# A change to a kernel

A Trainium2 kernel in Tile. Each change is traced through the code before it is run; then its result is given, and at the end why.

## The inputs

From the reference program:

~~~python
D_MODEL = 1024
BATCH = 1
SEQ = 512
DEPTH = 2
GRID_W = 64
CTX_LEN = 256
D_CONV = 512
CONV_K = 31
D_SSD = 512
SSD_HEADDIM = 64
SSD_HEADS = D_SSD // SSD_HEADDIM
SSD_GROUPS = 2
SSD_STATE = 128
SSD_CONV_K = 5
SSD_CHUNK = 128
D_BC = SSD_GROUPS * SSD_STATE
D_XBC = D_SSD + 2 * D_BC
D_MIX = D_CONV + D_SSD
D_IN = 2 * D_CONV + D_SSD + D_XBC + 2 * SSD_HEADS
MOE_GROUPS = 4
MOE_PER_GROUP = 4
N_EXPERTS = MOE_GROUPS * MOE_PER_GROUP
MOE_TOPK = 2
EXPERT_FF = 256
RMS_EPS = 1e-6
LN_EPS = 1e-5
kernel_name = "hymba_conformer_ssd_hmoe_prefix_dit"
_drawn_inputs = setup_inputs
def setup_inputs(seed: int = 0) -> dict:
    key = jax.random.key(seed)
    ks = iter(jax.random.split(key, 40))
    f32 = jnp.float32
    def nrm(shape, scale):
        return scale * jax.random.normal(next(ks), shape, f32)
    def gain(shape):
        return 1.0 + nrm(shape, 0.02)
    dt0 = jnp.exp(jax.random.uniform(next(ks), (DEPTH, 2, SSD_HEADS), f32,
                                     math.log(1e-3), math.log(1e-1)))
    return {
        "x": nrm((BATCH, SEQ, D_MODEL), 1.0),
        "c": nrm((BATCH, D_MODEL), 1.0),
        "ctx": nrm((BATCH, CTX_LEN, D_MODEL), 1.0),
        "c_ctx": nrm((D_MODEL,), 1.0),
        "w_ada": nrm((DEPTH, D_MODEL, 6 * D_MODEL), 0.5 * D_MODEL ** -0.5),
        "b_ada": nrm((DEPTH, 6 * D_MODEL), 0.02),
        "g_mix": gain((DEPTH, D_MODEL)),
        "g_ffn": gain((DEPTH, D_MODEL)),
        "w_in": nrm((DEPTH, D_MODEL, D_IN), D_MODEL ** -0.5),
        "conv_w": nrm((DEPTH, CONV_K, D_CONV), CONV_K ** -0.5),
        "conv_b": nrm((DEPTH, D_CONV), 0.02),
        "conv_ln_g": gain((DEPTH, D_CONV)),
        "conv_ln_b": nrm((DEPTH, D_CONV), 0.02),
        "ssd_conv_w": nrm((DEPTH, SSD_CONV_K, D_XBC), SSD_CONV_K ** -0.5),
        "ssd_conv_b": nrm((DEPTH, D_XBC), 0.02),
        "dt_bias": dt0 + jnp.log(-jnp.expm1(-dt0)),
        "a_log": jnp.log(jax.random.uniform(next(ks), (DEPTH, 2, SSD_HEADS), f32, 1.0, 16.0)),
        "d_skip": gain((DEPTH, SSD_HEADS)),
        "ssd_norm_g": gain((DEPTH, D_SSD)),
        "w_out": nrm((DEPTH, D_MIX, D_MODEL), D_MIX ** -0.5),
        "w_router_group": nrm((DEPTH, D_MODEL, MOE_GROUPS), D_MODEL ** -0.5),
        "b_router_group": nrm((DEPTH, MOE_GROUPS), 0.01),
        "w_router_expert": nrm((DEPTH, D_MODEL, N_EXPERTS), D_MODEL ** -0.5),
        "b_router_expert": nrm((DEPTH, N_EXPERTS), 0.01),
        "w_gate": nrm((DEPTH, N_EXPERTS, D_MODEL, EXPERT_FF), D_MODEL ** -0.5),
        "w_up": nrm((DEPTH, N_EXPERTS, D_MODEL, EXPERT_FF), D_MODEL ** -0.5),
        "w_down": nrm((DEPTH, N_EXPERTS, EXPERT_FF, D_MODEL), EXPERT_FF ** -0.5),
        "g_final": gain((D_MODEL,)),
    }
def setup_inputs(seed=0):
    import zlib
    import numpy as np
    out = dict(_drawn_inputs(seed))
    spreads = {}
    factors = {'ctx': 3.786,
     'c_ctx': 3.158,
     'g_mix': 3.989,
     'g_ffn': 3.431,
     'conv_b': 4.487,
     'conv_ln_g': 7.657,
     'conv_ln_b': 6.524,
     'ssd_conv_b': 4.738,
     'd_skip': 64.0,
     'ssd_norm_g': 6.37,
     'b_router_group': 8.0,
     'b_router_expert': 8.0,
     'g_final': 9.855}
    for name, (base, spread) in spreads.items():
        noise = np.random.default_rng([zlib.crc32(name.encode()), seed]).standard_normal(out[name].shape)
        drawn = base * np.exp(spread * noise) if base else spread * noise
        out[name] = jnp.asarray(drawn.astype(out[name].dtype))
    for name, factor in factors.items():
        out[name] = (out[name] * factor).astype(out[name].dtype)
    return out
~~~

## The kernel

This version passes the check below. Parts that the changes do not touch are left out, as marked.

~~~python
from contextlib import ExitStack, contextmanager
import concourse.bass as bass
import concourse.tile as tile
from concourse import mybir
from concourse.bass import ds
from concourse._compat import with_exitstack
F32 = mybir.dt.float32
F32R = mybir.dt.float32r
BF = mybir.dt.bfloat16
I32 = mybir.dt.int32
AF = mybir.ActivationFunctionType
OP = mybir.AluOpType
AX = mybir.AxisListType
PSUM = bass.MemoryType.PSUM
DRAM = bass.MemoryType.DRAM
P = 128
D = 1024
NL, NX = 512, 256
NT = NL + NX
K8 = 8
NE = 16
NH = 8
RMS_EPS = 1e-6
LN_EPS = 1e-5
NS = 3
CAPS = (([128] * NS, [208, 176, 160, 160, 144, 128, 112, 96, 96, 80, 80, 64, 48]),
        ([96] * NS, [160, 128, 112, 112, 96, 80, 80, 72, 72, 48, 48, 40, 40]))
ON_POOL = (2,)
MAXOV = (12, 11)
def bcast(src, offset, ap):
    return bass.AP(tensor=src.tensor, offset=src.offset + offset, ap=ap)
# ... lines 32 to 47 left out
def hybrid_kernel(ctx: ExitStack, tc: tile.TileContext, x, c, ctxt, c_ctx, w_ada, b_ada, g_mix, g_ffn,
# ... lines 49 to 53 left out
    V, G, S, T = nc.vector, nc.gpsimd, nc.scalar, nc.tensor
    const = ctx.enter_context(tc.tile_pool(name="const", bufs=1))
    main = ctx.enter_context(tc.tile_pool(name="main", bufs=1))
    sml = ctx.enter_context(tc.tile_pool(name="sml", bufs=2))
    psum = ctx.enter_context(tc.tile_pool(name="psum", bufs=2, space=PSUM))
    dram = ctx.enter_context(tc.tile_pool(name="dram", bufs=1, space=DRAM))
    @contextmanager
    def behind(*inss):
        with ExitStack() as st:
            for ins in inss:
                st.enter_context(tc.issue_after(ins.ins))
            yield
    def mm_tile():
        return psum.tile([P, 1024], F32, name="mm")
    def tp_tile():
        return psum.tile([P, 512], F32, name="tp")
    def sm_tile():
        return psum.tile([P, 512], F32, name="sm")
    def chunk(src, i):
        return src[i * P:(i + 1) * P, :].rearrange("p (s f) -> p s f", s=2)
    def halves(t):
        return t.rearrange("p (s f) -> p s f", s=2)
    def load_x():
        t = main.tile([P, 2, 6, 512], F32, name="bigA")
        for src, c0, c1 in ((x, 0, 4), (ctxt, 4, 6)):
            for h in range(2):
                nc.sync.dma_start(out=t[:, h, c0:c1, :],
                                  in_=src[0].rearrange("(c p) (s f) -> s p c f", p=P, s=2)[h])
        return t
    start_stack = ExitStack()
    startp = start_stack.enter_context(tc.tile_pool(name="startp", bufs=1))
    crow = startp.tile([16, P], F32, name="crow")
    nc.sync.dma_start(out=crow[0:8, :], in_=c[0].rearrange("(k p) -> k p", p=P))
    nc.sync.dma_start(out=crow[8:16, :], in_=c_ctx.rearrange("(k p) -> k p", p=P))
    X = load_x()
    ones = const.tile([P, P], F32, name="ones")
    V.memset(ones, 1.0)
    inv512 = const.tile([P, P], F32, name="inv512")
    V.memset(inv512, 1.0 / 512.0)
    def tri(name, pat, cm, op, dt=F32):
        t = const.tile([P, P], dt, name=name)
        G.affine_select(out=t, in_=ones, pattern=[[pat, P]], compare_op=op, fill=0.0, base=0,
                        channel_multiplier=cm)
        return t
    ident = tri("ident", 1, -1, OP.is_equal)
    LE = tri("LE", 1, -1, OP.is_ge)
    GE = tri("GE", -1, 1, OP.is_ge)
    GT = tri("GT", -1, 1, OP.is_gt)
    LT = tri("LT", 1, -1, OP.is_gt)
    LEm, GEm = [const.tile([P, P], F32, name=n) for n in ("LEm", "GEm")]
    for dst, src in ((LEm, LE), (GEm, GE)):
        V.tensor_scalar(dst, src, src[:, 63:64], None, op0=OP.subtract)
    LTb = const.tile([P, P], BF, name="LTb")
    V.tensor_copy(LTb, LT)
    onesb = const.tile([P, P], BF, name="onesb")
    V.memset(onesb, 1.0)
    sel8 = const.tile([P, 4, 2], F32, name="sel8")
    G.affine_select(out=sel8, in_=ones[:, 0:8].rearrange("p (j s) -> p j s", s=2),
                    pattern=[[-32, 4], [-1, 2]], compare_op=OP.is_equal, fill=0.0, base=0,
                    channel_multiplier=1)
    selsum = const.tile([P, 20], F32, name="selsum")
    tmp4 = startp.tile([P, 4, 20], F32, name="tmp4")
    G.affine_select(out=tmp4, in_=ones[:, 0:80].rearrange("p (j s) -> p j s", s=20),
                    pattern=[[-32, 4], [-1, 20]], compare_op=OP.is_equal, fill=0.0, base=0,
                    channel_multiplier=1)
    V.tensor_reduce(selsum, tmp4.rearrange("p j s -> p s j"), axis=AX.X, op=OP.add)
    iota128 = const.tile([P, P], F32, name="iota128")
    G.iota(iota128, pattern=[[1, P]], base=0, channel_multiplier=0, allow_small_or_imprecise_dtypes=True)
    tokid = const.tile([P, 2, 6], F32, name="tokid")
    G.iota(tokid[:, 0], pattern=[[0, 6]], base=0, channel_multiplier=1, allow_small_or_imprecise_dtypes=True)
    G.iota(tokid[:, 1], pattern=[[1, 6]], base=0, channel_multiplier=0, allow_small_or_imprecise_dtypes=True)
    zrow = const.tile([P, 8], F32, name="zrow")
    V.memset(zrow, 0.0)
    w4 = const.tile([P, 4], F32, name="w4")
    for j in range(4):
        G.memset(w4[:, j:j + 1], float(8 >> j))
    exp0 = const.tile([P, 1], F32, name="exp0")
    S.activation(exp0, zrow[:, 0:1], AF.Exp)
    lg = const.tile([P, 6, 20], F32, name="lg")
    mhalf = const.tile([P, 8], F32, name="mhalf")
    V.memset(mhalf, -0.5)
    def columns(rows, n, name, pool=const):
        ps = sm_tile()
        T.transpose(ps[:, :n], rows, ident[:n, :n])
        t = pool.tile([P, n], F32, name=name)
        V.tensor_copy(t, ps[:, :n])
        return t
    ccol = columns(crow, 16, "ccol", startp)
    csil = startp.tile([P, 16], F32, name="csil")
    S.activation(csil, ccol, AF.Silu)
    cstat = const.tile([P, K8, 16, 2], F32, name="cstat")
    V.tensor_copy(cstat, csil.rearrange("p (s k) -> p k s", s=2)[:, :, None, :].to_broadcast([P, K8, 16, 2]))
    start_stack.close()
    dtb = const.tile([P, 2, 16], F32, name="dtb")
    alog = const.tile([P, 2, 16], F32, name="alog")
    dsk = const.tile([P, 2, 8], F32, name="dsk")
    rb = const.tile([P, 2, 2, 20], F32, name="rb")
    wr = const.tile([P, 2, K8, 32], F32, name="wr")
    pcol = const.tile([P, 120], F32, name="pcol")
    cwcol = [const.tile([P, 124], F32, name=f"cwcol{l}") for l in range(2)]
    av = const.tile([P, 2, 16], F32, name="av")
    block0, capv, rowsh = [const.tile([P, 2, 16], F32, name=n) for n in ("block0", "capv", "rowsh")]
# ... lines 156 to 161 left out
    def params():
        prow = main.tile([120, P], F32, name="t4", bufs=8)
# ... lines 164 to 166 left out
        cwrow = main.tile([124, 2, P], F32, name="t4", bufs=8)
# ... lines 168 to 179 left out
        for rows, dst in ((prow, pcol), (cwrow[:, 0], cwcol[0]), (cwrow[:, 1], cwcol[1])):
# ... lines 181 to 188 left out
    def ada_steps(l, t):
        bt = main.tile([P, 512], F32, name="ad", bufs=3)
        nc.sync.dma_start(out=bt, in_=bcast(b_ada, l * 6144 + t * 2048, [[512, 4], [0, 32], [1, 512]]))
        gm = None
        if t != 1:
            gm = main.tile([P, 512], F32, name="ad", bufs=3)
# ... lines 195 to 200 left out
        for k in range(K8):
            w = main.tile([P, 2048], F32, name="wraw", bufs=3)
# ... lines 203 to 212 left out
        if t < 2:
# ... lines 214 to 217 left out
            at = const.tile([P, 4, 4, 2], F32, name="adaT")
# ... lines 219 to 227 left out
        if t > 0:
            ad = dram.tile([P, 512], F32, name=f"ada{l}{t}")
# ... lines 230 to 233 left out
    def ada_fill(n):
        while n and queue:
            if next(queue[0], "end") == "end":
                queue.pop(0)
            else:
                n -= 1
    def shift1(l, k, s):
        return adaT[l][:, k % 4, k // 4, s:s + 1]
    def gain1(l, k, s):
        return adaT[l][:, k % 4, 2 + k // 4, s:s + 1]
    def row_bcast(l, *which, tile=None):
        r = main.tile([P, 2, 2, 512], F32, name="wraw", bufs=3) if tile is None else tile
        for i, (t, jj, s) in enumerate(which):
            nc.sync.dma_start(out=r[:, i], in_=bcast(adad[l, t], (64 * jj + s) * 512,
                                                     [[0, P], [32 * 512, 2], [1, 512]]))
        return [r[:, i] for i in range(len(which))]
    def rstd_of(ss, n, width, eps):
        ms = sml.tile([P, 8], F32, name="ms")
        V.tensor_scalar(ms[:, :n], ss[:, :n], 1.0 / width, eps, op0=OP.mult, op1=OP.add)
        r = sml.tile([P, 8], F32, name="rstd")
        G.tensor_tensor(r[:, :n], ms[:, :n], mhalf[:, :n], op=OP.pow)
        return r
    streams = ((0, 4, 0, NL, 0), (4, 6, NL, NT, 1))
    def sumsq(src, ss, i):
        junk = main.tile([P, D], F32, name="t4", bufs=8)
        S.activation(halves(junk), src, AF.Square, accum_out=ss[:, i:i + 1])
    def big(q, dt=F32R):
        ts = (main.tile([P, K8, NL], dt, name=f"HL{q}"), main.tile([P, K8, NX], dt, name=f"HC{q}"))
        return lambda k, a, b: ts[0][:, k, a:b] if a < NL else ts[1][:, k, a - NL:b - NL]
    def modulate(src, n, hi, lo, scale, bias, mode):
        t = main.tile([P, 512], F32, name="ad", bufs=3)
        if mode == 0:
            V.tensor_scalar(t[:, :n], src, scale, bias, op0=OP.mult, op1=OP.add)
        else:
            S.activation(t[:, :n], src, AF.Identity, scale=scale, bias=bias)
        S.copy(hi, t[:, :n])
        (G if mode == 2 else V).tensor_sub(lo, t[:, :n], hi)
    def xcol(X, i, k):
        return X[:, k // 4, i, (k % 4) * P:(k % 4 + 1) * P]
    def norm_in(X, begin):
        ss = sml.tile([P, 8], F32, name="ss")
        for c0, c1, t0, t1, s in streams:
# ... lines 276 to 280 left out
        st = ExitStack()
        raw = st.enter_context(tc.tile_pool(name="rawp", bufs=1)).tile([P, K8, NT], F32, name="raw")
        for c0, c1, t0, t1, s in streams:
# ... lines 284 to 292 left out
        hh, hl = big(0), big(1)
# ... lines 294 to 299 left out
    def norm_pair(h, i0, combine):
        dg = []
        for i in (i0, i0 + 1):
            junk = combine(i)
            ss = sml.tile([P, 8], F32, name="ss")
            S.activation(halves(junk), X[:, :, i, :], AF.Square, accum_out=ss[:, 0:1])
            r = rstd_of(ss, 1, D, RMS_EPS)
            d = main.tile([P, P], F32, name="diag", bufs=2)
# ... lines 308 to 310 left out
        for k in range(0, K8, 2):
# ... lines 312 to 319 left out
            t = main.tile([P, 512], F32, name="ad", bufs=3)
# ... lines 321 to 325 left out
    def load_w(src, c0, n, extra=None):
# ... lines 327 to 329 left out
        for k0 in range(0, K8, kper):
            t = main.tile([P, kper, w], F32, name="wp", bufs=2)
# ... lines 332 to 338 left out
    def split_w(raw, eng):
        parts = []
        kper = K8 // len(raw)
        for t in raw:
            hi = main.tile([P, kper, t.shape[2]], F32R, name="t4", bufs=8)
            lo = main.tile([P, kper, t.shape[2]], F32R, name="t4", bufs=8)
            S.copy(hi, t)
            eng.tensor_sub(lo, t, hi)
            parts.append((hi, lo))
        return [(lambda k, a, b, q=q: parts[k // kper][q][:, k % kper, a:b]) for q in range(2)]
    def weights(reqs, eng, first=()):
        raw = [load_w(*reqs[0])]
        nxt = None
        for i in range(len(reqs)):
            cur = nxt if nxt is not None else split_w(raw.pop(0), (*first, eng)[0])
            nxt = None
            if i + 1 < len(reqs):
                raw.append(load_w(*reqs[i + 1]))
                nxt = split_w(raw.pop(0), (*first[i + 1:], eng)[0])
            yield cur
    def mm3(dst, k, lh, ll, rh, rl):
        T.matmul(dst, lh, rh, start=(k == 0), stop=False)
        T.matmul(dst, lh, rl, start=False, stop=False)
        T.matmul(dst, ll, rh, start=False, stop=(k == K8 - 1))
    cts = (4, 5, 0, 1, 2, 3, 6, 7)
    def in_weights(l):
        wi = w_in[l]
        reqs = []
        for i in range(4):
            reqs += [(wi, 512 + P * i, P), (wi, P * i, P)]
        reqs += [(wi, 1024, 256, 2560)]
        reqs += [(wi, 1536 + P * ct, P) for ct in cts]
        reqs += [(wi, 1280, 256)]
        return weights(reqs, G, (V, V, V, V) if l else ())
    slotc = const.tile([P, 2, 6], I32, name="slotc")
    for l in range(2):
        last = l == 1
        stream = nxt_stream if last else in_weights(0)
        first = []
        if l == 0:
            hh, hl = norm_in(X, lambda: first.append(next(stream)))
            queue.extend(ada_steps(*lt) for lt in ((0, 1), (0, 2), (1, 0)))
        else:
            first.append(nxt_first)
            hh, hl = h1 = big(0), big(1)
            for i0 in (0, 2):
                norm_pair(h1, i0, combine)
            moe_stack.close()
            queue.extend(ada_steps(*lt) for lt in ((1, 1), (1, 2)))
        mix_stack = ExitStack()
        mixp = mix_stack.enter_context(tc.tile_pool(name=f"mix{l}", bufs=1, reuse_waits="tile"))
        def vtile():
            t = mixp.tile([P, 4, NT], F32, name="v")
            return [t[:, i] for i in range(4)]
        vt = vtile()
        for n, b in (("Y", 3), ("t2", 2)):
            mixp.tile([P, 512], F32, name=n, bufs=b)
        dtr, dts, dA, ncum = [mixp.tile([P, 2, 6, 8], F32, name=n) for n in ("dtr", "dts", "dA", "ncum")]
        ex = mixp.tile([P, 3, 2, 6, 8], F32, name="ex")
        BT = mixp.tile([P, 2, NT], F32, name="BT")
        CT = mixp.tile([P, 2, NT], F32, name="CT")
        def proj_T(wh, wl, full):
            ps = mm_tile()
            for k in range(K8):
                for t0, t1 in ((0, NL), (NL, NT))[:2 if full else 1]:
                    mm3(ps[:, t0:t1], k, wh(k, 0, P), wl(k, 0, P),
                        hh(k, t0, t1), hl(k, t0, t1))
            return ps
        ng = NL if last else NT
        for i in range(4):
            wh, wl = first.pop() if first else next(stream)
            ps = proj_T(wh, wl, not last)
            S.activation(vt[i][:, :ng], ps[:, :ng], AF.Sigmoid)
            ada_fill(1)
            wh, wl = next(stream)
            ps = proj_T(wh, wl, not last)
            V.tensor_mul(vt[i][:, :ng], ps[:, :ng], vt[i][:, :ng])
            if last and i == 2:
                norm_pair(h1, 4, combine)
            ada_fill(2)
        xz = main.tile([P, 2, 6, 512], F32, name="bigA")
        xs, zs = xz[:, 0], xz[:, 1]
        def z_chunk(half, i, wh, wl):
            n = 272 if half == 0 else 256
            only_dt = last and i >= 4
            if only_dt and half == 1:
                return
            a = 256 if only_dt else 0
            ps = mm_tile() if half else tp_tile()
            for k in range(K8):
                mm3(ps[:, a:n], k, hh(k, i * P, (i + 1) * P), hl(k, i * P, (i + 1) * P),
                    wh(k, a, n), wl(k, a, n))
            if half:
                V.tensor_copy(zs[:, i, 256:512], ps[:, 0:256])
            elif not only_dt:
                S.activation(zs[:, i, 0:256], ps[:, 0:256], AF.Silu)
            if half == 0:
                V.tensor_add(dtr[:, :, i, :], ps[:, 256:272].rearrange("p (d h) -> p d h", d=2),
                             dtb[:, l].rearrange("p (d h) -> p d h", d=2))
        wh, wl = next(stream)
        for i in range(6):
            z_chunk(0, i, wh, wl)
        ada_fill(3)
        nch = 6
        f96 = lambda t: t.rearrange("p d c h -> p (d c h)")
        spt = main.tile([P, 512], F32, name="ad", bufs=3)
        u, den, s2, hn = [spt[:, 96 * j:96 * j + 96] for j in range(4)]
        V.tensor_scalar(den, f96(dtr), -1.0, None, op0=OP.mult)
        V.tensor_tensor(den, den, f96(dtr), op=OP.min)
        S.activation(u, den, AF.Exp)
        V.tensor_scalar(den, u, 2.0, None, op0=OP.add)
# ... lines 450 to 457 left out
        V.scalar_tensor_tensor(f96(dts), f96(dtr), 0.0, hn, op0=OP.max, op1=OP.add)
        V.tensor_mul(dA, dts, av[:, l].rearrange("p (d h) -> p d h", d=2)[:, :, None, :].to_broadcast([P, 2, 6, 8]))
        cumd = dram.tile([96, P], F32, name=f"cumd{l}")
        def decays():
# ... lines 462 to 471 left out
            cumT = main.tile([P, 512], F32, name="ad", bufs=3)
            V.tensor_scalar(cumT[0:96, 0:P], pt[0:96, 0:P], -1.0, None, op0=OP.mult)
            nc.sync.dma_start(out=cumd, in_=cumT[0:96, 0:P])
        def t2_tile():
            return mixp.tile([P, 512], F32, name="t2", bufs=2)
        def hbc(t, d, c, n):
            return t[:, d, c, :, None].to_broadcast([P, NH, n])
        def hview(t):
            return t.rearrange("p (h q) -> p h q", h=NH)
        def xbc_tile(ct):
            wh, wl = next(stream)
            full = not (last and ct >= 6)
            ps = proj_T(wh, wl, full)
            xpt = main.tile([P, 776], F32, name="t4", bufs=8)
            for a, b in ((0, 2), (514, 518), (774, 776)):
                G.memset(xpt[:, a:b], 0.0)
            S.copy(xpt[:, 2:514], ps[:, 0:512])
            n = 512
            if full:
                S.copy(xpt[:, 518:774], ps[:, 512:768])
                n = 772
            xa = main.tile([P, 772], F32, name="t4", bufs=8)
            for tap in range(5):
                col = pcol[:, 40 + (l * 5 + tap) * 8 + ct:41 + (l * 5 + tap) * 8 + ct]
                if tap == 0:
                    V.tensor_scalar(xa[:, :n], xpt[:, 0:n], col, None, op0=OP.mult)
                else:
                    V.scalar_tensor_tensor(xa[:, :n], xpt[:, tap:tap + n], col, xa[:, :n],
                                           op0=OP.mult, op1=OP.add)
            bcol = pcol[:, 24 + l * 8 + ct:25 + l * 8 + ct]
            segs = ((0, 512, 0), (512, 768, 516))[:2 if full else 1]
            for t0, t1, a0 in segs:
                if ct < 4:
                    dst = xa[:, a0:a0 + t1 - t0]
                elif ct < 6:
                    dst = BT[:, ct - 4, t0:t1]
                else:
                    dst = CT[:, ct - 6, t0:t1]
                S.activation(dst, xa[:, a0:a0 + t1 - t0], AF.Silu, bias=bcol)
                if ct < 4:
                    pt = tp_tile()
                    nch = (t1 - t0) // P
                    for q in range(nch):
                        T.transpose(pt[:, q * P:(q + 1) * P], dst[:, q * P:(q + 1) * P], ident)
                    c0 = t0 // P
                    S.copy(xs[:, c0:c0 + nch, ct * P:(ct + 1) * P],
                           pt[:, :nch * P].rearrange("p (c f) -> p c f", f=P))
        for n, ct in enumerate(cts[:6]):
            xbc_tile(ct)
            if n == 3:
                decays()
            ada_fill(1 + ct % 2)
        def rest():
            for ct in cts[6:]:
                xbc_tile(ct)
                yield
            wh, wl = next(stream)
            for i in range(6):
                z_chunk(1, i, wh, wl)
                if i % 2:
                    yield
            n = 4 if last else 6
            S.activation(zs[:, :n, 256:512], zs[:, :n, 256:512], AF.Silu)
            yield
        ada_fill(99)
        left = rest()
        def fill(n):
            for _ in range(n):
                next(left, None)
        def tapc(k, ct):
            return cwcol[l][:, k * 4 + ct:k * 4 + ct + 1]
        acc = mixp.tile([P, 4, NT], F32, name="acc")
        def conv_lat(ct, eng):
            src, dst = vt[ct], acc[:, ct]
            eng.tensor_scalar(dst[:, :NL], src[:, :NL], tapc(15, ct), None, op0=OP.mult)
            s3 = src[:, :NL].rearrange("p (r w) -> p r w", w=64)
            d3 = dst[:, :NL].rearrange("p (r w) -> p r w", w=64)
            for k in range(31):
                o = k - 15
# ... lines 551 to 561 left out
        def conv_ctx(ct, eng):
            src, dst = vt[ct], acc[:, ct]
            eng.tensor_scalar(dst[:, NL:NT], src[:, NL:NT], tapc(15, ct), None, op0=OP.mult)
            for k in range(31):
                o = k - 15
                if o == 0:
                    continue
                a0, a1 = NL + max(0, -o), NT - max(0, o)
                eng.scalar_tensor_tensor(dst[:, a0:a1], src[:, a0 + o:a1 + o], tapc(k, ct), dst[:, a0:a1],
                                         op0=OP.mult, op1=OP.add)
        def conv_ctx2(ct):
# ... lines 573 to 575 left out
            for k in range(31):
# ... lines 577 to 580 left out
                t = mixp.tile([P, 512], F32, name="Y", bufs=3).rearrange("p (c t) -> p c t", c=2)
# ... lines 582 to 587 left out
        for ct in range(4):
# ... lines 589 to 627 left out
        sng = main.tile([P, 512], F32, name="ad", bufs=3)
        nc.sync.dma_start(out=sng, in_=bcast(ssd_norm_g, l * 512, [[0, P], [1, 512]]))
        Sb, Sa, Sc = [main.tile([P, 4, 512], F32, name="wraw", bufs=3) for _ in range(3)]
        St = {4: [Sa[:, 0], Sa[:, 1]], 5: [Sa[:, 2], Sa[:, 3]], 1: [Sb[:, 0], Sb[:, 1]],
              2: [Sb[:, 2], Sb[:, 3]], 0: [Sc[:, 0], None], 3: [None, Sc[:, 1]]}
        v4 = lambda t: t.rearrange("p d (h q) -> p d h q", h=NH)
        both = lambda t, c, n: t[:, :, c, :, None].to_broadcast([P, 2, NH, n])
        for c in (4, 5, 0, 3, 1, 2):
            xw = main.tile([P, 2, 512], F32, name="t4", bufs=8)
            G.tensor_mul(v4(xw), hview(xs[:, c, :])[:, None].to_broadcast([P, 2, NH, 64]), both(ex[:, 1], c, 64))
            pt = tp_tile()
            for g in range(2):
# ... lines 640 to 642 left out
            for d in range(2):
# ... lines 644 to 646 left out
                for g in range(2):
                    T.matmul(ps[:, g * 256:(g + 1) * 256], Bt[:, g * P:(g + 1) * P],
                             xw[:, d, g * 256:(g + 1) * 256], start=True, stop=True)
                S.copy(St[c][d], ps)
        fill(1)
        chain = ((4, 5, 0, 1, 2), (5, 4, 3, 2, 1))
        for i in range(1, 5):
            for d in range(2):
                c0, c1 = chain[d][i - 1], chain[d][i]
                t = mixp.tile([P, 512], F32, name="Y", bufs=3)
                V.tensor_mul(hview(t), hview(St[c0][d]), hbc(ex[:, 2], d, c1, 64))
                (G if d else V).tensor_add(St[c1][d], St[c1][d], t)
        ln_fill()
        fill(1)
        ln_fill()
        fill(99)
        prev = ({5: 4, 0: 5, 1: 0, 2: 1, 3: 2}, {4: 5, 3: 4, 2: 3, 1: 2, 0: 1})
        def prep(c):
            for d in range(2):
                e = E[c % 2][d]
                nc.sync.dma_start(out=e.rearrange("p h q -> p (h q)"),
                                  in_=bcast(cumd, (d * 48 + c * 8) * P, [[0, P], [1, NH * P]]))
                G.affine_select(out=e, in_=e, pattern=[[0, NH], [(1, -1)[d], P]],
                                compare_op=OP.is_ge, fill=-1e30, base=0, channel_multiplier=(-1, 1)[d])
                for h in range(NH):
                    S.activation(e[:, h, :], e[:, h, :], AF.Exp, bias=ncum[:, d, c, h:h + 1])
        def scores(c):
            pq = sm_tile()
            for g in range(2):
                T.matmul(pq[:, g * P:(g + 1) * P], BT[:, g, c * P:(c + 1) * P], CT[:, g, c * P:(c + 1) * P],
                         start=True, stop=True)
            dirs = [d for d in range(2) if c in prev[d]]
            pf = mm_tile()
            for d in dirs:
                H = St[prev[d][c]][d]
                for g in range(2):
                    T.matmul(pf[:, d * 512 + g * 256:d * 512 + (g + 1) * 256], CT[:, g, c * P:(c + 1) * P],
                             H[:, g * 256:(g + 1) * 256], start=True, stop=True)
            for d in range(2):
                e = E[c % 2][d].rearrange("p (g h) q -> p g h q", g=2)
                V.tensor_mul(e, e, pq[:, :256].rearrange("p (g q) -> p g q", g=2)[:, :, None, :].to_broadcast([P, 2, 4, P]))
            G.tensor_mul(v4(xdt), hview(xs[:, c, :])[:, None].to_broadcast([P, 2, NH, 64]), both(dts, c, 64))
            Y = mixp.tile([P, 512], F32, name="Y", bufs=3)
            G.tensor_mul(hview(Y), hview(xs[:, c, :]), dsk[:, l, :, None].to_broadcast([P, NH, 64]))
            for i, d in enumerate(dirs):
                t = t2_tile()
                V.tensor_mul(hview(t), hview(pf[:, d * 512:(d + 1) * 512]), hbc(ex[:, 0], d, c, 64))
                (V if i else G).tensor_add(Y, Y, t)
            return Y
        def inside(c, Y):
            pyT = sm_tile()
            for h in range(0, NH, 2):
                for d in range(2):
                    for j in range(2):
                        T.matmul(pyT[64 * j:64 * j + 64, h * 64:h * 64 + P], xdt[:, d, (h + j) * 64:(h + j + 1) * 64],
                                 E[c % 2][d][:, h + j, :], start=(d == 0), stop=(d == 1))
            yT = t2_tile()
            S.copy(yT, pyT)
            py = tp_tile()
            for f in range(4):
                T.transpose(py[:, f * P:(f + 1) * P], yT[:, f * P:(f + 1) * P], ident)
            V.tensor_add(Y, Y, py)
            V.tensor_mul(Y, Y, zs[:, c, :])
            ss = sml.tile([P, 8], F32, name="ss")
            S.activation(yT, Y, AF.Square, accum_out=ss[:, 0:1])
            r = rstd_of(ss, 1, 512.0, RMS_EPS)
            V.scalar_tensor_tensor(Y, Y, r[:, 0:1], sng, op0=OP.mult, op1=OP.mult)
        def turn_y(c, Y):
            pt = tp_tile()
            for f in range(4):
                T.transpose(pt[:, f * P:(f + 1) * P], Y[:, f * P:(f + 1) * P], ident)
            p3 = pt.rearrange("p (f t) -> p f t", f=4)
            ks = slice(4, 8)
            S.copy(mh(ks, c * P, (c + 1) * P), p3)
            V.tensor_sub(ml(ks, c * P, (c + 1) * P), p3, mh(ks, c * P, (c + 1) * P))
        for _ in ln:
            pass
        mh, ml = big(0), big(1)
        act_streams = streams[:1 if last else 2]
        def out_weights(n4):
            raw, hi, lo = [], [], []
            if n4 == 2:
                t2 = main.tile([P, 2, 4, 256], F32R, name="wraw", bufs=3)
            for h in range(2):
                raw.append(main.tile([P, 4, 256], F32, name="wp", bufs=2))
                nc.sync.dma_start(out=raw[h], in_=w_out[l][512 * h:512 * h + 512, 256 * n4:256 * n4 + 256]
                                  .rearrange("(k p) n -> p k n", p=P))
            for h in range(2):
                if n4 == 2:
                    hi.append(t2[:, h])
                    t = mixp.tile([P, 2, NT], F32R, name=("BT", "CT")[h])
                    lo.append(t.rearrange("p a b -> p (a b)")[:, :1024].rearrange("p (k n) -> p k n", k=4))
                else:
                    hi.append(main.tile([P, 4, 256], F32R, name="t4", bufs=8))
                    lo.append(main.tile([P, 4, 256], F32R, name="t4", bufs=8))
                S.copy(hi[h], raw[h])
                (V if n4 == 0 else G).tensor_sub(lo[h], raw[h], hi[h])
            return [(lambda k, a, b, t=t: t[k // 4][:, k % 4, a:b]) for t in (hi, lo)]
        def residual(i):
            src = (chunk(xsave, i) if last else chunk(x[0], i)) if i < 4 else chunk(ctxt[0], i - 4)
            nc.sync.dma_start(out=X1[:, :, i, :], in_=src)
        def out_proj(n4, w, i0):
            wh, wl = w
            cs = slice(256 * (n4 % 2), 256 * (n4 % 2) + 256)
            ps = mm_tile()[:, 0:512]
            for i in range(i0, i0 + 2):
                d = ps[:, (i - i0) * 256:(i - i0 + 1) * 256]
                for k in range(K8):
                    mm3(d, k, mh(k, i * P, (i + 1) * P), ml(k, i * P, (i + 1) * P), wh(k, 0, 256), wl(k, 0, 256))
            t = main.tile([P, 2, 256], F32, name="ad", bufs=3)
            V.tensor_mul(t, ps.rearrange("p (c f) -> p c f", c=2),
                         rows[i0 // 4][:, n4 // 2, None, cs].to_broadcast([P, 2, 256]))
            xc = X1[:, n4 // 2, i0:i0 + 2, cs]
            V.tensor_add(xc, xc, t)
        X1 = xz
        order = tuple(range(ng // P))
        K3 = mixp.tile([P, 3, NH, P], F32, name="v")
        E = ((K3[:, 0], K3[:, 1]), (K3[:, 2], Sc[:, 2:4].rearrange("p a (h q) -> p (a h) q", q=P)))
        def split_conv(cts):
            for ct in cts:
                for t0, t1 in ((0, NL), (NL, NT))[:1 if last else 2]:
                    S.copy(mh(ct, t0, t1), acc[:, ct, t0:t1])
                    (V if ct % 2 else G).tensor_sub(ml(ct, t0, t1), acc[:, ct, t0:t1], mh(ct, t0, t1))
        prep(0)
        split_conv(range(4))
        acc2 = mixp.tile([P, 3, 2, 512], F32, name="acc")
        xdt = acc2[:, 0]
        rows = row_bcast(l, *[(1, 0, st[4]) for st in act_streams], tile=acc2[:, 1:3])
        ws, units, Ys = {}, [], {}
        for c in order:
            Ys[c] = scores(c)
            if c < order[-1]:
                prep(c + 1)
            if units:
                out_proj(*units.pop(0))
            if c:
                turn_y(c - 1, Ys[c - 1])
                residual(c - 1)
            inside(c, Ys[c])
            if c < 2 or c == 4:
                ws[min(c, 2)] = out_weights(min(c, 2))
            if c and c % 2 == 0:
                units += [(n4, ws[n4], c - 2) for n4 in range(2)]
        turn_y(c, Ys[c])
        residual(c)
        for n4 in range(2, 4):
            if n4 not in ws:
                ws[n4] = out_weights(n4)
        for u in units + [(n4, ws[n4], c - 1) for n4 in range(2)]:
            out_proj(*u)
        nchk = 4 if last else 6
        ntok = nchk * P
        h2d = dram.tile([ntok, D], F32, name=f"h2d{l}")
        mods = [row_bcast(l, (2, 0, st[4]), (1, 1, st[4])) for st in act_streams]
        hTs = [main.tile([P, 4, 256], F32, name="t4", bufs=8) for _ in range(2)]
        class Pair:
            def __init__(self, i0):
                self.i0, (self.gr, self.sr) = i0, mods[i0 // 4]
                if (nchk - i0) % 4:
                    x = [main.tile([P, D], F32, name="wp", bufs=2) for _ in range(2)]
                    self.x = [(t[:, 0:512], t[:, 512:1024]) for t in x]
                else:
                    self.x = [[mixp.tile([P, 512], F32, name=n, bufs=b) for _ in range(2)] for n, b in (("t2", 2), ("Y", 3))]
                self.ss = sml.tile([P, 2, 3], F32, name="ss3")
                self.pg = None
            def scale(self, n):
                h, f0, f1 = ((0, 0, 512), (1, 0, 256), (1, 256, 512))[n]
                for j, x in enumerate(self.x):
                    xc = X1[:, h, self.i0 + j, f0:f1]
                    V.tensor_mul(x[h][:, f0:f1], xc, self.gr[:, h, f0:f1])
                    junk = main.tile([P, 512], F32, name="ad", bufs=3)
                    S.activation(junk[:, f0:f1], xc, AF.Square, accum_out=self.ss[:, j, n:n + 1])
            def norm(self):
                ms = sml.tile([P, 2], F32, name="ms2")
                V.tensor_reduce(ms, self.ss, axis=AX.X, op=OP.add)
                self.r = rstd_of(ms, 2, D, RMS_EPS)
            def store(self):
                for j, x in enumerate(self.x):
                    i = self.i0 + j
                    for h in range(2):
                        V.scalar_tensor_tensor(x[h], x[h], self.r[:, j:j + 1], self.sr[:, h], op0=OP.mult, op1=OP.add)
                        nc.scalar.dma_start(out=h2d[i * P:(i + 1) * P, h * 512:(h + 1) * 512], in_=x[h])
# ... lines 829 to 842 left out
            def finish(self):
                lT = main.tile([P, 512], F32, name="ad", bufs=3)
                self.last_copy = S.copy(lT[:, 0:256], self.pg[:, 0:256])
                pt = tp_tile()
                for j in range(2):
                    T.matmul(pt[:, j * 20:(j + 1) * 20], lT[:, j * P:(j + 1) * P], selsum, start=True, stop=True)
                for j in range(2):
                    V.scalar_tensor_tensor(lg[:, self.i0 + j, :], pt[:, j * 20:(j + 1) * 20], self.r[:, j:j + 1],
                                           rb[:, l, self.i0 // 4, :], op0=OP.mult, op1=OP.add)
        pr = None
        for i0 in order[::2]:
# ... lines 854 to 868 left out
        moep = moe_stack.enter_context(tc.tile_pool(name=f"moe{l}", bufs=1, reuse_waits="tile"))
# ... lines 870 to 874 left out
        ysl = dram.tile([nrow + 1, D], F32, name=f"ysl{l}")
        nc.sync.dma_start(out=ysl[nrow:nrow + 1, :].rearrange("o (p k) -> (o p) k", p=P), in_=zrow)
        def part(m, q):
            if m % 2 == 0 or q == 0:
                j = q if m % 2 == 0 else 0
                if m % 2 == 0:
                    t, td = main.tile([P, 4096], F32R, name=f"HL{q}"), main.tile([P, 2048], F32R, name=f"HC{q}")
                    gu = [t[:, 0:2048], t[:, 2048:4096]]
                else:
                    gu = [main.tile([P, 2048], F32R, name="wraw", bufs=3) for _ in range(2)]
                    td = main.tile([P, 2048], F32R, name="wraw", bufs=3)
                return gu, [td[:, 0:1024], td[:, 1024:2048]]
            t = moep.tile([P, 4096], F32R, name="C01")
            return [t[:, 0:2048], t[:, 2048:4096]], [main.tile([P, D], F32R, name="wp", bufs=2) for _ in range(2)]
        def load_piece(e, j):
            t = moep.tile([P, D], F32, name=f"raw{j}")
            w = (w_gate, w_up, w_down)[j // 2]
            src = w[l][e] if isinstance(e, int) else w[l][ds(e, 1)].rearrange("a r f -> (a r) f")
            src = src.rearrange("(p k) f -> p k f", p=P)
            n = src.shape[1] // 2
            nc.sync.dma_start(out=t.rearrange("p (k f) -> p k f", k=n), in_=src[:, n * (j % 2):n * (j % 2) + n, :])
            return t
        raw, parts, gu, dn = {}, {}, {}, {}
        raw[0] = [load_piece(0, j) for j in range(6)]
        before = moep.tile([P, 16, 16], F32, name="before")
        G.affine_select(out=before, in_=ones[:, 0:1, None].to_broadcast([P, 16, 16]), pattern=[[1, 16], [-1, 16]],
                        compare_op=OP.is_gt, fill=0.0, base=0, channel_multiplier=0)
# ... lines 902 to 907 left out
        def rt(name, *shape, dt=F32):
            return moep.tile([P, *shape], dt, name=name)
        C = nchk
        L4, L16 = lg[:, :C, 0:4], lg[:, :C, 4:20]
        w4c = w4[:, None, :].to_broadcast([P, C, 4])
        def bc4(t):
            return t[:, :, None].to_broadcast([P, C, 4])
        def largest(out, vals):
            V.tensor_reduce(out, vals, axis=AX.X, op=OP.max)
            return out
# ... lines 918 to 930 left out
        V.scalar_tensor_tensor(keyg, ge, 0.0, w4c, op0=OP.is_ge, op1=OP.mult)
        V.scalar_tensor_tensor(key1, el, 0.0, w4e, op0=OP.is_ge, op1=OP.mult)
        largest(m1, key1)
        largest(mg, keyg)
        V.tensor_tensor(oh1, key1, bce(m1), op=OP.is_equal)
        V.tensor_tensor(ohg, keyg, bc4(mg), op=OP.is_equal)
# ... lines 937 to 939 left out
        V.scalar_tensor_tensor(key2, key2, 0.0, w4e, op0=OP.is_ge, op1=OP.mult)
        largest(m2, key2)
        V.tensor_tensor(oh2, key2, bce(m2), op=OP.is_equal)
        OH = rt("OH", 2, C, 16)
# ... lines 944 to 957 left out
        V.tensor_reduce(den, egx, axis=AX.X, op=OP.add)
        S.activation(ev.rearrange("p c g -> p (c g)"), v2, AF.Exp)
        V.tensor_mul(ev, ev, ohg)
        V.tensor_reduce(vs, ev, axis=AX.X, op=OP.add)
# ... lines 962 to 974 left out
        TW = rt("TW", 2 * C, NS, 5, dt=BF)
        V.tensor_mul(TW, OH.rearrange("p q c e -> p (q c) e")[:, :, 0:NS, None].to_broadcast([P, 2 * C, NS, 5]),
                     tv[:, :, None, :].to_broadcast([P, 2 * C, NS, 5]))
        def token_weight(pt, n, idx, cw):
            p3 = pt[:, :5 * n].rearrange("p (b v) -> p b v", v=5)
            tid = rt(f"tid{n}", n)
            V.tensor_scalar(tid, p3[:, :, 1], 128.0, None, op0=OP.mult)
            V.tensor_tensor(idx, tid, p3[:, :, 0], op=OP.add)
            return V.tensor_reduce(cw, p3[:, :, 2:5], axis=AX.X, op=OP.add)
# ... lines 984 to 987 left out
        for e in range(NS):
            RK = main.tile([P, C, P], BF, name="t4", bufs=8)
# ... lines 990 to 995 left out
        def split_load(i, engs, nxt, pieces=range(6)):
            if pieces[0] == 0:
                parts[i] = [part(i, q) for q in range(2)]
                gu[i], dn[i] = [p[0] for p in parts[i]], [p[1] for p in parts[i]]
                raw[i + 1] = []
            for j in pieces:
                r, eng = raw[i][j], engs[j]
                hi, lo = [p[0][j // 2][:, j % 2 * D:(j % 2 + 1) * D] if j < 4 else p[1][j % 2] for p in parts[i]]
                S.copy(hi, r)
                eng.tensor_sub(lo, r, hi)
                if nxt is not None:
                    raw[i + 1].append(load_piece(nxt, j))
        gathered = []
        def gather(icol, n=P):
            xg = main.tile([P, D], F32, name="t4", bufs=8)
            gathered.append(G.indirect_dma_start(out=xg[:n], out_offset=None, in_=h2d,
                                                 in_offset=bass.IndirectOffsetOnAxis(ap=icol[:n], axis=0)))
            return xg
        def turned(xg, n=P):
            xg3 = xg.rearrange("t (p k) -> t k p", k=K8)
            for h in range(2):
                pt = tp_tile()
                for k in range(4):
                    T.transpose(pt[:, k * P:k * P + n], xg3[:n, 4 * h + k, :], ident[:n, :n])
                yield slice(4 * h, 4 * h + 4), pt.rearrange("p (k t) -> p k t", k=4)[:, :, :n]
        def turn(xg, n):
            xh, xl = [main.tile([P, K8, P], F32R, name="t4", bufs=8)[:, :, :n] for _ in range(2)]
            for ks, pt in turned(xg, n):
                S.copy(xh[:, ks, :], pt)
                V.tensor_sub(xl[:, ks, :], pt, xh[:, ks, :])
            return xh, xl
        def swiglu(ph, wcol, n=P):
            hid = main.tile([P, 512], F32, name="ad", bufs=3)[:n, 0:256]
            S.activation(hid, ph[:n, 0:256], AF.Silu)
            V.scalar_tensor_tensor(hid, hid, wcol[:n], ph[:n, 256:512], op0=OP.mult, op1=OP.mult)
            return hid
        def up(w, xT, ph, q, n):
            xh, xl = xT
            for k in range(K8):
                fs = slice(k * 256, (k + 1) * 256)
                mm3(ph[:n, q * 256:(q + 1) * 256], k, xh[:, k, :], xl[:, k, :], w[0][q][:, fs], w[1][q][:, fs])
        def turned_hid(hid, n=P):
            pt = sm_tile()
            h3 = hid.rearrange("t (p k) -> t k p", k=2)
            for k in range(2):
                T.transpose(pt[:, k * P:k * P + n], h3[:, k, :], ident[:n, :n])
            return pt[:, 0:256].rearrange("p (k t) -> p k t", k=2)[:, :, :n]
        def turn_hid(hid, n):
            pt = turned_hid(hid, n)
            hT = main.tile([P, 2, 2, P], F32R, name="ad", bufs=3)[:, :, :, :n]
            S.copy(hT[:, 0], pt)
            V.tensor_sub(hT[:, 1], pt, hT[:, 0])
            return hT
        def down(w, hT, b):
# ... lines 1050 to 1055 left out
            y = main.tile([P, D], F32, name="t4", bufs=8)
# ... lines 1057 to 1063 left out
        def expert(i):
            p, static = items[i][:2]
            return p if static else nc.sync.value_load(eidi[0:1, p:p + 1], min_val=NS, max_val=NE - 1)
        def slots():
            n = NE - NS
            sqPO = main.tile([P, 2, 16, 16], F32, name="ad", bufs=3)
# ... lines 1070 to 1078 left out
            eid = moep.tile([1, 16], F32, name="eid")
            V.tensor_mul(sq[0:1], PO[0:1].rearrange("o e p -> o p e"), iota128[0:1, None, :16].to_broadcast([1, 16, 16]))
            V.tensor_reduce(eid, sq[0:1], axis=AX.X, op=OP.add)
            eidi = moep.tile([1, 16], I32, name="eidi")
# ... lines 1083 to 1100 left out
            SL = rt("SL", C, 16)
# ... lines 1102 to 1105 left out
            OHS = sq[:, :2 * C, :].rearrange("p (q c) e -> p q c e", q=2)
# ... lines 1107 to 1118 left out
        def slot_tokens():
            RK = [main.tile([P, C, P], BF, name="t4", bufs=8) for q in range(2)]
# ... lines 1121 to 1123 left out
            BO = main.tile([P, 2 * C, nblk], BF, name="ad", bufs=3)
            V.tensor_tensor(BO, iota128[:, None, :nblk].to_broadcast([P, 2 * C, nblk]),
                            bf.rearrange("p q c -> p (q c)")[:, :, None].to_broadcast([P, 2 * C, nblk]), op=OP.is_equal)
            BV = main.tile([P, 2 * C, nblk, 5], BF, name="t4", bufs=8)
# ... lines 1128 to 1139 left out
            eb = moep.tile([1, M_x + 1], F32, name="eb")
            ebc = moep.tile([1, M_x, 16], F32, name="ebc")
# ... lines 1142 to 1146 left out
            ebi = moep.tile([1, M_x + 1], I32, name="ebi")
            V.tensor_copy(ebi, eb)
            idxd = dram.tile([M_x, P], I32, name=f"idxd{l}")
            cwd = dram.tile([M_x, P], F32, name=f"cwd{l}")
            ebd = dram.tile([M_x, 1], I32, name=f"ebd{l}")
# ... lines 1152 to 1188 left out
        with tc.For_i(0, nrun) as i:
            ic = moep.tile([P, 1], I32, name="icl")
            nc.sync.dma_start(out=ic, in_=idxd[ds(i, 1)].rearrange("a p -> p a"))
            wc = moep.tile([P, 1], F32, name="wcl")
            nc.sync.dma_start(out=wc, in_=cwd[ds(i, 1)].rearrange("a p -> p a"))
            ec = moep.tile([1, 1], I32, name="ecl")
# ... lines 1195 to 1197 left out
            xT = main.tile([P, K8, P], F32, name="t4", bufs=8)
# ... lines 1199 to 1205 left out
            hT = main.tile([P, 512], F32, name="ad", bufs=3)
# ... lines 1207 to 1212 left out
            y = main.tile([P, D], F32, name="t4", bufs=8)
            V.tensor_copy(y, py)
            icf = moep.tile([P, 1], F32, name="icf")
            V.tensor_copy(icf, ic)
            for c0, c1, t0, t1, s in act_streams:
                for j in range(c0, c1):
                    pick = moep.tile([P, P], F32, name="pick")
# ... lines 1220 to 1223 left out
                    t = main.tile([P, D], F32, name="t4", bufs=8)
# ... lines 1225 to 1227 left out
        if not last:
            nxt_stream = in_weights(1)
            nxt_first = next(nxt_stream)
            xsave = dram.tile([NL, D], F32, name="xsave")
        def combine(i, last=last):
            if i == 0:
                bufs.extend(moep.tile([P, D], F32, name=f"raw{j}") for j in range(4))
            elif i in (2, 3):
                t = main.tile([P, 2048], F32, name="wraw", bufs=3)
                bufs.extend(t[:, j * D:(j + 1) * D] for j in range(2))
            elif i >= 4:
                bufs.extend(main.tile([P, D], F32, name="t4", bufs=8) for j in range(2))
# ... lines 1240 to 1250 left out
        X = X1
    for i in range(4):
        o = combine(i)
        ss = sml.tile([P, 8], F32, name="ss")
# ... lines 1255 to 1259 left out
_INS = ["x", "c", "ctx", "c_ctx", "w_ada", "b_ada", "g_mix", "g_ffn", "w_in", "conv_w", "conv_b",
# ... lines 1261 to 1263 left out
_OUTS = [((1, 512, 1024), "float32")]
def kernel(**inputs):
# ... lines 1266 to 1272 left out
    for name in _INS:
        a = _np.ascontiguousarray(inputs[name])
        arrays[f"in_{name}_dram"] = a
        args.append(nc.dram_tensor(f"in_{name}_dram", a.shape, _mybir.dt.from_np(a.dtype), kind="ExternalInput").ap())
    for i, (shape, dtype) in enumerate(_OUTS):
        dt = _mybir.dt.from_np(_np.dtype(dtype))
        args.append(nc.dram_tensor(f"out_{i}_dram", shape, dt, kind="ExternalOutput").ap())
# ... lines 1280 to 1285 left out
~~~

## The check

Each version is built for the chip and then run in the instruction-level simulator with its race detector on. The run must end, and the outputs must be finite and agree with the reference within bounds. A version can fail by a data race, a semaphore race, a deadlock, NaN or inf, wrong values, a read of memory that it has not written, or a refusal by the build. The simulator fills memory that was never written with NaN and refuses most reads of bytes that still belong to an earlier tile. Tile gives a tile its slot at its first write; tiles of one tag take their slots in the order in which the code first writes them, while other ready work may be reordered; a deadlock over slots is found when the kernel is built.

## Change 1, to the kernel above

~~~diff
--- before.py
+++ after.py
@@ -405,6 +405,7 @@
                         hh(k, t0, t1), hl(k, t0, t1))
             return ps
         ng = NL if last else NT
+        order = (0, 1, 2, 3) if last else (4, 5, 0, 1, 2, 3)
         for i in range(4):
             wh, wl = first.pop() if first else next(stream)
             ps = proj_T(wh, wl, not last)
@@ -526,13 +527,11 @@
                 xbc_tile(ct)
                 yield
             wh, wl = next(stream)
-            for i in range(6):
-                z_chunk(1, i, wh, wl)
-                if i % 2:
-                    yield
-            n = 4 if last else 6
-            S.activation(zs[:, :n, 256:512], zs[:, :n, 256:512], AF.Silu)
-            yield
+            for i in order[::2]:
+                for j in (i, i + 1):
+                    z_chunk(1, j, wh, wl)
+                S.activation(zs[:, i:i + 2, 256:512], zs[:, i:i + 2, 256:512], AF.Silu)
+                yield
         ada_fill(99)
         left = rest()
         def fill(n):
@@ -659,7 +658,6 @@
         ln_fill()
         fill(1)
         ln_fill()
-        fill(99)
         prev = ({5: 4, 0: 5, 1: 0, 2: 1, 3: 2}, {4: 5, 3: 4, 2: 3, 1: 2, 0: 1})
         def prep(c):
             for d in range(2):
@@ -685,7 +683,9 @@
             for d in range(2):
                 e = E[c % 2][d].rearrange("p (g h) q -> p g h q", g=2)
                 V.tensor_mul(e, e, pq[:, :256].rearrange("p (g q) -> p g q", g=2)[:, :, None, :].to_broadcast([P, 2, 4, P]))
-            G.tensor_mul(v4(xdt), hview(xs[:, c, :])[:, None].to_broadcast([P, 2, NH, 64]), both(dts, c, 64))
+            for d in range(2):
+                G.tensor_mul(xdt[d].rearrange("p g (h q) -> p g h q", q=64), xs[:, c, :].rearrange("p (g h q) -> p g h q", g=2, q=64),
+                             dts[:, d, c].rearrange("p (g h) -> p g h", g=2)[:, :, :, None].to_broadcast([P, 2, 4, 64]))
             Y = mixp.tile([P, 512], F32, name="Y", bufs=3)
             G.tensor_mul(hview(Y), hview(xs[:, c, :]), dsk[:, l, :, None].to_broadcast([P, NH, 64]))
             for i, d in enumerate(dirs):
@@ -698,7 +698,7 @@
             for h in range(0, NH, 2):
                 for d in range(2):
                     for j in range(2):
-                        T.matmul(pyT[64 * j:64 * j + 64, h * 64:h * 64 + P], xdt[:, d, (h + j) * 64:(h + j + 1) * 64],
+                        T.matmul(pyT[64 * j:64 * j + 64, h * 64:h * 64 + P], xdt[d][:, h // 4, (h + j) % 4 * 64:((h + j) % 4 + 1) * 64],
                                  E[c % 2][d][:, h + j, :], start=(d == 0), stop=(d == 1))
             yT = t2_tile()
             S.copy(yT, pyT)
@@ -721,7 +721,7 @@
             V.tensor_sub(ml(ks, c * P, (c + 1) * P), p3, mh(ks, c * P, (c + 1) * P))
         for _ in ln:
             pass
-        mh, ml = big(0), big(1)
+        mh, ml = hh, hl
         act_streams = streams[:1 if last else 2]
         def out_weights(n4):
             raw, hi, lo = [], [], []
@@ -759,34 +759,38 @@
             xc = X1[:, n4 // 2, i0:i0 + 2, cs]
             V.tensor_add(xc, xc, t)
         X1 = xz
-        order = tuple(range(ng // P))
         K3 = mixp.tile([P, 3, NH, P], F32, name="v")
         E = ((K3[:, 0], K3[:, 1]), (K3[:, 2], Sc[:, 2:4].rearrange("p a (h q) -> p (a h) q", q=P)))
-        def split_conv(cts):
-            for ct in cts:
-                for t0, t1 in ((0, NL), (NL, NT))[:1 if last else 2]:
-                    S.copy(mh(ct, t0, t1), acc[:, ct, t0:t1])
-                    (V if ct % 2 else G).tensor_sub(ml(ct, t0, t1), acc[:, ct, t0:t1], mh(ct, t0, t1))
-        prep(0)
-        split_conv(range(4))
-        acc2 = mixp.tile([P, 3, 2, 512], F32, name="acc")
-        xdt = acc2[:, 0]
-        rows = row_bcast(l, *[(1, 0, st[4]) for st in act_streams], tile=acc2[:, 1:3])
+        def split_conv(i0):
+            t0, t1, ks = i0 * P, (i0 + 2) * P, slice(0, 4)
+            S.copy(mh(ks, t0, t1), acc[:, :, t0:t1])
+            (V if i0 % 4 else G).tensor_sub(ml(ks, t0, t1), acc[:, :, t0:t1], mh(ks, t0, t1))
+        prep(order[0])
+        xdt = [acc[:, 2 * d:2 * d + 2, NL:NT] for d in range(2)]
+        rows = acc[:, :, :NL].rearrange("p (i h) f -> p i h f", h=2)
         ws, units, Ys = {}, [], {}
-        for c in order:
+        for n, c in enumerate(order):
+            if n == 0 and not last:
+                fill(1)
+                split_conv(4)
             Ys[c] = scores(c)
-            if c < order[-1]:
-                prep(c + 1)
+            if n + 1 < len(order):
+                prep(order[n + 1])
+            if n < 2:
+                fill(1)
+                split_conv(2 * n)
+            if n == 1:
+                rows = row_bcast(l, *[(1, 0, st[4]) for st in act_streams], tile=rows)
             if units:
                 out_proj(*units.pop(0))
-            if c:
-                turn_y(c - 1, Ys[c - 1])
-                residual(c - 1)
+            if n:
+                turn_y(order[n - 1], Ys[order[n - 1]])
+                residual(order[n - 1])
             inside(c, Ys[c])
-            if c < 2 or c == 4:
-                ws[min(c, 2)] = out_weights(min(c, 2))
-            if c and c % 2 == 0:
-                units += [(n4, ws[n4], c - 2) for n4 in range(2)]
+            if n < 2 or n == 4:
+                ws[min(n, 2)] = out_weights(min(n, 2))
+            if n and n % 2 == 0:
+                units += [(n4, ws[n4], order[n - 2]) for n4 in range(2)]
         turn_y(c, Ys[c])
         residual(c)
         for n4 in range(2, 4):
~~~

### Trace

1. The hunks in order:
 - `order` is defined early: (4,5,0,1,2,3) in layer 0, (0,1,2,3) in layer 1.
 - `rest()` makes the second z half in pairs, with Silu per pair.
 - `fill(99)` goes.
 - `xdt` becomes two views of `acc`, so its writer in `scores` and its reader in `inside` change.
 - `mh, ml` become `hh, hl` (tags HL0/1, HC0/1).
 - `acc2` goes. `rows` and `xdt` lie in `acc`, `split_conv` works by token pair, and the chunk loop runs over `enumerate(order)`.
 - Unedited but affected: `for i0 in order[::2]`, `Pair`, and the tags wraw, t4, wp, t2, Y.

2. Does `rest()` still run to its end? It yields after ct 6 and ct 7, then once per pair: 5 yields in layer 0, 4 in layer 1. Two `fill(1)` calls remain before the loop in printed lines, which cover ct 6 and 7, so both halves of `CT` are written before `scores` reads them. The loop fills three times in layer 0 (n=0 twice, n=1) and twice in layer 1, which finishes pairs (4,5),(0,1),(2,3) and (0,1),(2,3). A fill in an unseen line would only run a pair sooner; `next(left, None)` tolerates the end. The last stream request is taken once, at the third step.

3. Is `zs[:, c, 256:512]` activated before `inside` reads it? Layer 0: c=4 at n=0 follows the first fill, c=5 at n=1, c=0 at n=2, c=2 at n=4; all pairs are ready by n=1. Layer 1: c=0 at n=0 follows `fill(1)`; c=2 at n=2 follows the second. `residual(i)` overwrites `X1[:, :, i, :]`, the same bytes as xs and zs of chunk i, but only after `inside(i)` in code order. Layer 1 no longer passes chunks 4 and 5 to half 1, where `z_chunk` returned without work. Nothing is missing.

4. Is `hh` overwritten while still needed? `z_chunk(1, i)` reads columns i*128..i*128+127 for all eight k.
 - Layer 0, n=0: chunks 4,5 are read, then `split_conv(4)` writes columns 512..767 of k 0..3. Chunks 0,1 are read, then `split_conv(0)` writes 0..255.
 - n=1: chunks 2,3 are read, then `split_conv(2)` writes 256..511. `turn_y(4)` then writes k 4..7 of columns 512..639.
 - The `proj_T` readers for ct 6 and 7 come in the two earlier fills.
 Every reader precedes its overwriter in code, in one tile, so the tracked WAR edges order them. Every column of k 0..7 that `out_proj` reads has been rewritten: k 0..3 by `split_conv`, k 4..7 by `turn_y`.

5. Are the slice forms legal? `mh(slice(0,4), 512, 768)` picks `ts[1][:, 0:4, 0:256]`; `mh(.., 256, 512)` stays in `ts[0]`. Shapes are [128,4,256] on both sides. The subtract on G has SBUF operands only.

6. `acc` in place. `xdt[d]` is `acc[:, 2d:2d+2, 512:768]`; d=0 and d=1 are disjoint. In layer 0 `split_conv(4)` reads columns 512..767 before `scores(4)` writes them; layer 1 has no conv results in the context columns of acc, only `xdt`. `rows` covers columns 0..511 as [P,2,2,512], filled by DMA at n=1 after `split_conv(0)` and `split_conv(2)`. The first `out_proj` is popped at n=3, and `rows[i0 // 4]` is rows[1] for i0=4. Layer 1 fills and uses only rows[0].

7. `xdt` arithmetic. The writer has [P,2,4,64] on all three operands, head 4g+h. The reader takes `h // 4` and `(h + j) % 4 * 64`: h=0,j=1 gives g 0, 64..127; h=4,j=0 gives g 1, 0..63; h=6,j=1 gives g 1, 192..255. h is even, so h+j never crosses a group. The values agree.

8. E buffers: the order 4,5,0,1,2,3 alternates parity, so `prep` of the next chunk never hits the chunk in use, at 5→0 included. `dirs`: c=4 gives [1], c=5 gives [0]. `pf` is read only for those.

9. Units: n=2 queues i0=order[0]=4, after `turn_y(5)` and both residuals; n=4 queues i0=0; the tail uses c-1=2 with c=3. Layer 1: n=2 queues 0, the tail 2. Each pair appears once.

10. t4 slots. A 256-wide z weight is likely four tiles (load_w is partly left out), now kept until the fill of n=1. `out_weights(0)` takes four more at n=0, 8 of 8. `out_weights(1)` takes four at the end of n=1, after the last z pair has been read. No later reader is needed for release.

11. wraw slots at n=4: does `out_weights(2)` ask for a slot while all three are live? c is 2 there, and `scores(3)` still reads St[2][0] in Sb and St[4][1] in Sa; Sc[:,2:4] is E for c=3. Before the change Sb was already finished at c=4. So the copy into `t2` must wait for matmuls later in the code. Those matmuls need CT, the states and a `pf` buffer whose earlier holders are all consumed earlier; none needs `t2`, its wp raw tiles or the new lo tiles. Other ready work may be issued past a blocked first write. The lo tiles under BT and CT already had this shape, since `scores(5)` read BT and CT after `out_weights(2)`. Once `scores(3)` has run, Sa and Sb free: there is no cycle.

12. Final loop: `order[::2]` is now 4,0,2 in layer 0. `(nchk - i0) % 4` is 2, 2, 0, so pairs 4 and 0 both take the two wp buffers consecutively and pair 2 takes t2/Y; formerly they alternated. Pair 0's scaling must wait for pair 4's store and logits. Those read only pair 4's own tiles, its norm and `mods[1]` in the printed methods. The loop body and the logits are left out, and `behind` edges there could force an order, so this cannot be settled. With no such edge the printed methods only serialise. `lg`, `h2d` and `mods` are indexed by i0, so visiting order does not change values.

13. PSUM: the moved z chunks use `mm_tile` and drain by V copies into zs before the next holder; tags are unchanged and banks are kept apart by tile.

14. Weighing: no printed line shows a wrong value, an unwritten read or an unordered access. The riskiest new access is the write of conv results into `hh`, closed by `fill(1)` standing before each `split_conv`. What remains is a possible slot stall: wraw at n=4, closed by step 11, and the consecutive wp pairs, partly unseen. The forecast is a pass, with a deadlock as the main alternative.

Verdict before the run: it passes the check (chance of passing: 72 in 100).

### Result

The version passed the check.

## Why change 1 passed

A near version read memory that it had not written, or went out of bounds:

~~~text
RuntimeError: Attempt to read data for sbuf tensor v_2433 (id: 267) accessed memory that's potentially conflicting with
  - v_2147 (line 391, id: 227)
~~~

From that version to this one:

~~~diff
--- before.py
+++ after.py
@@ -775,5 +775,5 @@
                 split_conv(4)
             Ys[c] = scores(c)
-            if c < order[-1]:
+            if n + 1 < len(order):
                 prep(order[n + 1])
             if n < 2:
~~~

The easiest place to break was the guard on `prep`. Layer 0 now walks `order` as (4, 5, 0, 1, 2, 3), so the largest chunk is no longer last. `E[c % 2]` gets its values for chunk c only from `prep(c)`, and `scores(c)` then multiplies it in place through `V.tensor_mul(e, e, ...)`. The line `if n + 1 < len(order):` counts positions: it is true for n = 0 to 4, so with `prep(order[0])` each of the six chunks is prepared before its `scores`.

The near version kept `if c < order[-1]:`. There `order[-1]` is 3, and 4 < 3 and 5 < 3 are both false, so `prep(5)` and `prep(0)` never ran. `scores(5)` then read `E[1][0]`, which is `K3[:, 2]`, a part of the `v` tile that nothing had written. Its bytes likely still belonged to the earlier `v` tile from `vtile`, which fits the message naming `v_2433` and `v_2147`. The kernel before the change had an ascending `order`, where the value test and the position test agree; layer 1 still has one.

The deciding rule, each part of a tile written before its first read, is stated in the check, and the message reports a breach of it. The other moved storage also holds: the second z half of a pair is read from `hh` by the `fill(1)` standing before the `split_conv` that overwrites that pair.

The trace in hindsight. The forecast was right. Steps 2 to 4 decided most of it: the counts of five and four yields, and the z reads before each write into `hh`, recount correctly. Step 8 came nearest to the near fault. It checked that parity alternates, but never evaluated the guard over 4, 5, 0, 1, 2, 3, so the real risk closed only in part. Steps 10 and 12 rested on left-out lines (`load_w`, the `Pair` loop and logits). The result settles the slot doubts in steps 10 to 12 for the build and simulator. A chip was not run.

To carry over. When a loop's visiting order is changed from ascending to another order, evaluate every guard that compares the loop value with the last element, and check that each buffer prepared one trip ahead is written before its first read.
